# A change to a kernel

A Trainium2 kernel in raw Bass. Each change is traced through the code before it is run; then its result is given, and at the end why.

## The inputs

From the reference program:

~~~python
D_MODEL = 1024
BATCH = 1
SEQ = 512
DEPTH = 2
GRID_W = 64
CTX_LEN = 256
HEAD_DIM = 64
MIX_WIDTH = D_MODEL
ATT_WIDTH = MIX_WIDTH // 2
RET_WIDTH = MIX_WIDTH // 4
FOURIER_WIDTH = MIX_WIDTH - ATT_WIDTH - RET_WIDTH
ATT_Q_HEADS = ATT_WIDTH // HEAD_DIM
ATT_KV_HEADS = ATT_Q_HEADS // 4
ATT_GROUP = ATT_Q_HEADS // ATT_KV_HEADS
KV_WIDTH = ATT_KV_HEADS * HEAD_DIM
WINDOW = 128
BLOCK = 128
RET_HEADS = RET_WIDTH // HEAD_DIM
RET_CHUNK = 128
FOURIER_GROUPS = 4
FOURIER_DIM = FOURIER_WIDTH // FOURIER_GROUPS
PROJ_SIZES = (ATT_WIDTH, KV_WIDTH, KV_WIDTH, RET_WIDTH, RET_WIDTH, RET_WIDTH, RET_WIDTH, RET_WIDTH, FOURIER_WIDTH)
PROJ_WIDTH = ATT_WIDTH + 2 * KV_WIDTH + 5 * RET_WIDTH + FOURIER_WIDTH
D_FF = 4 * D_MODEL
N_MOD = 6
ROPE_BASE = 10000.0
EPS = 1e-6
NEG_INF = -1e30
kernel_name = 'hybrid_parallel_heads_dit_block'
_drawn_inputs = setup_inputs
def setup_inputs(seed: int = 0) -> dict:
    key = jax.random.key(seed)
    ks = jax.random.split(key, 20)
    f32 = jnp.float32
    def nrm(k, shape, scale):
        return jax.random.normal(k, shape, f32) * scale
    base_logit = jnp.asarray(np.log(2.0 ** (5 + np.arange(RET_HEADS)) - 1.0), f32)
    return {
        'x': nrm(ks[0], (BATCH, SEQ, D_MODEL), 1.0),
        'c': nrm(ks[1], (BATCH, D_MODEL), 1.0),
        'ctx': nrm(ks[2], (BATCH, CTX_LEN, D_MODEL), 1.0),
        'c_ctx': nrm(ks[3], (D_MODEL,), 1.0),
        'w_mod': nrm(ks[4], (DEPTH, D_MODEL, N_MOD * D_MODEL), 0.5 * D_MODEL ** -0.5),
        'b_mod': nrm(ks[5], (DEPTH, N_MOD * D_MODEL), 0.01),
        'norm1_g': 1.0 + nrm(ks[6], (DEPTH, D_MODEL), 0.01),
        'norm2_g': 1.0 + nrm(ks[7], (DEPTH, D_MODEL), 0.01),
        'w_in': nrm(ks[8], (DEPTH, D_MODEL, PROJ_WIDTH), D_MODEL ** -0.5),
        'w_out': nrm(ks[9], (DEPTH, MIX_WIDTH, D_MODEL), MIX_WIDTH ** -0.5),
        'q_norm_g': 1.0 + nrm(ks[10], (DEPTH, HEAD_DIM), 0.01),
        'k_norm_g': 1.0 + nrm(ks[11], (DEPTH, HEAD_DIM), 0.01),
        'attn_sink': nrm(ks[12], (DEPTH, ATT_Q_HEADS), 0.5),
        'ret_decay_logit': base_logit[None, None, :] + nrm(ks[13], (DEPTH, 2, RET_HEADS), 0.1),
        'ret_gn_g': 1.0 + nrm(ks[14], (DEPTH, RET_WIDTH), 0.01),
        'fourier_w': nrm(ks[15], (DEPTH, FOURIER_GROUPS, FOURIER_DIM, FOURIER_DIM), FOURIER_DIM ** -0.5),
        'w_ff1': nrm(ks[16], (DEPTH, D_MODEL, D_FF), D_MODEL ** -0.5),
        'w_ff2': nrm(ks[17], (DEPTH, D_FF, D_MODEL), D_FF ** -0.5),
    }
def setup_inputs(seed=0):
    import zlib
    import numpy as np
    out = dict(_drawn_inputs(seed))
    spreads = {}
    factors = {'norm1_g': 8.0,
     'norm2_g': 8.0,
     'q_norm_g': 8.0,
     'k_norm_g': 8.0,
     'attn_sink': 8.0,
     'ret_gn_g': 8.0}
    for name, (base, spread) in spreads.items():
        noise = np.random.default_rng([zlib.crc32(name.encode()), seed]).standard_normal(out[name].shape)
        drawn = base * np.exp(spread * noise) if base else spread * noise
        out[name] = jnp.asarray(drawn.astype(out[name].dtype))
    for name, factor in factors.items():
        out[name] = (out[name] * factor).astype(out[name].dtype)
    return out
~~~

## The kernel

This version passes the check below. Parts that the changes do not touch are left out, as marked.

~~~python
import concourse.bass as bass
from concourse import mybir
from contextlib import ExitStack
P = 128
D, DEPTH, LAT, CTX = 1024, 2, 512, 256
KT = D // P
NT, NL = (LAT + CTX) // P, LAT // P
COLS = LAT + CTX
HD = 64
FL, FC = LAT // 2 + 1, CTX // 2 + 1
GROUPS = [(0, 512), (512, 512), (1024, 512), (1536, 512), (2048, 256)]
DFF = 4096
# ... lines 13 to 15 left out
UP, UO, UF = 18, 8, 64
TAIL = 12
BASE = [0, UP + UO + UF + TAIL]
# ... lines 19 to 22 left out
NSA = 4
# ... lines 24 to 30 left out
TABLE = T_TMP + TMP_W
# ... lines 32 to 39 left out
def build(nc, a):
# ... lines 41 to 43 left out
    def sb(name, shape, dt=fp32):
        return stack.enter_context(nc.sbuf_tensor(name, shape, dt))
# ... lines 46 to 53 left out
    X = sb("X", [P, KT, COLS])
    (rs,), (Ahi, Alo) = overlay(
        [("ret_scratch", [P, 24, 512], fp32)],
        [("Ahi", [P, KT, COLS], f32r), ("Alo", [P, KT, COLS], f32r)])
    (Xin, rows, maskf, modst), (Zc,), (Pb, PTs, AO, klk, modat, matt, kh), (Hhi, Hlo, tmpt), (Shi, Slo), (Pq, Pk, Pr, Pg, Pu) = overlay(
        [("Xin", [P, NT, D], fp32), ("rows", [P, 2, P], fp32), ("maskf", [P, 2, P], fp32),
         ("modst", [P, NST, UE], fp32)],
        [("Zc", [P, 2, 2, CTX], fp32)],
        [("Pb", [P, 2, 640], fp32), ("PTs", [P, 2, 640], fp32), ("AO", [P, 512], fp32), ("klk", [P, NT, 512], f32r),
         ("modat", [P, NSA, UE], fp32), ("matt", [P, 2, 2, MCH], fp32), ("kh", [P, 2, COLS], f32r)],
# ... lines 64 to 67 left out
    PG = [Pq, Pk, Pr, Pg, Pu]
    (Tb, Ab, sqb, _, macc), (outs,), (_, _, scr), (qT, kT, rqT, rkT) = overlay(
        [("Tb", [P, 2, COLS], fp32), ("Ab", [P, 2, COLS], fp32), ("sqb", [P, 2, COLS], fp32), ("skip_scr", [P, COLS], fp32),
         ("macc", [P, 2, 512], fp32)],
        [("outs", [P, NL, D], fp32)],
        [("skip_q", [P, 4, COLS], fp32), ("skip_k", [P, COLS], fp32), ("scr", [P, 3, 512], fp32)],
        [("qT", [P, 4, COLS], fp32), ("kT", [P, COLS], fp32), ("rqT", [P, 2, COLS], fp32), ("rkT", [P, 2, COLS], fp32)])
    raw = sb("raw", [P, 2, UE])
    (qs,), (W3,), (modraw,) = overlay([("qs", [P, 2, 2, 4, P], f32r)], [("W3", [P, 2, UE], f32r)], [("modraw", [P, 2, UE], fp32)])
# ... lines 77 to 79 left out
    raws = [raw[:, 0, :], raw[:, 1, :], raw3]
    whis = [Whi[:, 0, :], Whi[:, 1, :], W3[:, 0, :]]
    wlos = [Wlo[:, 0, :], Wlo[:, 1, :], W3[:, 1, :]]
# ... lines 83 to 85 left out
    warm = sb("warm", [P, 1])
# ... lines 87 to 113 left out
    den = sb("den", [P, 2, 8])
    esi = sb("esi", [P, 8])
    es = sb("es", [P, 8])
# ... lines 117 to 134 stand in the diff
    mod_in = [stack.enter_context(nc.semaphore(f"mod_in{i}")) for i in range(2)]
    modat_in = [stack.enter_context(nc.semaphore(f"modat_in{i}")) for i in range(NSA)]
    modst_in = [stack.enter_context(nc.semaphore(f"modst_in{i}")) for i in range(NST)]
# ... lines 138 to 143 left out
    CW = [COLS, LAT]
    LATENT, CONTEXT, BOTH = (0, LAT), (LAT, COLS), (0, COLS)
    NORMS = [(0, 0, BOTH), (0, 1, LATENT), (0, 1, CONTEXT), (1, 0, LATENT), (1, 0, CONTEXT), (1, 1, LATENT)]
    WIDE_LOW = (3, 4)
    LIN = [0, 128]
    LIN_FF = [16, LIN[1] + 8]
    RES = [0, 88]
    RES_FF = [16, RES[1] + 8]
    HID = [0, 36]
    MOD0 = 16
    MOD1 = 53
    DFT_FIRST = [28, 101]
    MID = 33
    LATE = 41
    WALK = [[4, 5, 0, 1, 2, 3], [5, 4, 3, 2, 1, 0]]
    HPOS = [0, 2, 1, 3]
    def columns_of(span):
        return [(c0, c1, s) for c0, c1, s in ((LAT, COLS, 1), (0, LAT, 0)) if span[0] <= c0 and c1 <= span[1]]
    trs = []
# ... lines 163 to 168 stand in the diff
            for k in range(8):
                ITEMS.append((l, b, k // 2 + 4 * (k % 2), k))
    ITEM_FIRST = [0, 8 * TT[0]]
# ... lines 172 to 191 left out
        return rs[:, 14 + 2 * (t % 2) + d, :]
    def kv_at(e):
# ... lines 194 to 200 stand in the diff
        return klk[:, 3 * g:3 * g + 3, 256:512]
    NST_E = 2 * (NT - 1)
# ... lines 203 to 208 stand in the diff
    def a_lo_name(j):
        return ("a_lo_even", "a_lo_odd")[j % 2]
    def a_lo(n, j):
        return S[a_lo_name(j)], 4 * n + j // 2 + 1
    TAIL0 = UP + UO + 63
    THIRD = BASE[1] + UP + UO + 2
# ... lines 215 to 224 left out
    def raw_count(u):
        if in_tail(u):
            return (u - TAIL0) // 3 + 1 + ((TAIL0 + 1) // 2, TAIL0 // 2, 0)[slot_of(u)]
        if u == THIRD:
            return (BASE[1] - 1 - TAIL0) // 3 + 2
        return u // 2 + 1 - ((3 if u > THIRD else 2, 3)[u % 2] if u >= BASE[1] else 0)
# ... lines 231 to 263 left out
    def _(sp):
        def w_load(u, slot, dst, src, first):
            if not first:
                sp.wait_ge(S["lo_done"], (slot_before(u) if isinstance(u, int) else u - 2) + 1)
            sp.dma_start(dst, src).then_inc(raw_in[slot], 16)
        def m_load(w, slot, dst, src):
            if not isinstance(w, int) or w > MOD0 + 1:
                sp.wait_ge(S["mod_used"], w - 1 - MOD0)
            sp.dma_start(dst, src).then_inc(mod_in[slot], 16)
# ... lines 273 to 278 left out
        def proj_src(l, u):
            g, part = u // 4, u % 4
            c0, n = GROUPS[g]
# ... lines 282 to 284 left out
        def ff1_src(l, f):
            return a["w_ff1"][l].rearrange("(k p) n -> p k n", p=P)[:, :, bass.ds(f * P, P)]
# ... lines 287 to 329 left out
        def amid(i):
            if i == 0:
                sp.wait_ge(S["g_cent"], NT)
            if i >= NSA:
                sp.wait_ge(S["mod_used"], MID + i - NSA + 1 - MOD0)
            sp.dma_start(modat[:, i % NSA, :].rearrange("p (k n) -> p k n", k=2), mod_src(0, 7 + i // 4, i % 4)).then_inc(modat_in[i % NSA], 16)
# ... lines 336 to 338 left out
        for l in range(DEPTH):
            u0 = BASE[l]
            for u in range(UP):
                dst = (r2 if u < 16 else r4)((u0 + u) % 2)
                if u0 + u >= 2:
                    w_load(u0 + u, (u0 + u) % 2, dst, proj_src(l, u), False)
                if l == 0 and 4 <= u < 16:
                    beside(12 + u)
# ... lines 347 to 359 stand in the diff
                        amid(i)
                    sp.wait_ge(S["lin_ready"], 1)
# ... lines 362 to 366 left out
            uf = u0 + UP + UO
            def half(c, mod):
                for k in range(8):
# ... lines 370 to 373 left out
                    else:
                        w_load(u, slot, r4(slot), ff2_src(l, c, k - 4), False)
                    if mod:
                        slot = (MOD1 + k) % 2
                        m_load(MOD1 - 8 + c * 8 + k, slot, m2(slot), mod_src(1, c * 2 - 2 + k // 4, k % 4))
                    elif l == 0 and k < 3:
# ... lines 380 to 385 stand in the diff
            if l == 0:
                sp.wait_ge(S["lin_ready"], UO)
                tmp_load(1)
                half(0, False)
                with sp.Fori(1, 7) as c:
# ... lines 391 to 397 left out
            for i, (w, c, k) in enumerate(last):
                u = uf + 60 + i
                x = raws[slot_of(u)]
                if u == TAIL0:
                    sp.wait_ge(S["mod_evac"], 24)
                if w == 1:
# ... lines 404 to 413 stand in the diff
        nc.gpsimd.memset(ones[:, :], 1.0).then_inc(S["pool_init"], 1)
        nc.gpsimd.memset(epst[:, :], EPS).then_inc(S["pool_init"], 1)
        nc.gpsimd.memset(SD[:, :, :, :, :], 0.0).then_inc(S["sd_zero"], 1)
        def low_parts(u0, u1):
            with pool.Fori(u0 // 2, u1 // 2) as i:
                for s in range(2):
                    pool.wait_ge(S["hi_done"], i * 2 + s + 1)
                    nc.gpsimd.tensor_tensor(Wlo[:, s, :], raw[:, s, :], Whi[:, s, :], ALU.subtract).then_inc(S["lo_done"], 1)
        def low_part(u):
            pool.wait_ge(S["hi_done"], u + 1)
            nc.gpsimd.tensor_tensor(Wlo[:, u % 2, :], raw[:, u % 2, :], Whi[:, u % 2, :], ALU.subtract).then_inc(S["lo_done"], 1)
# ... lines 425 to 438 left out
        def norm(n):
            c0, c1 = NORMS[n][2]
# ... lines 441 to 443 left out
        def mid(i):
            src, acc, part, wd, w = modat[:, i % NSA, :], matt[:, i // 4], i % 4, 20 + i, MID + i - MOD0
# ... lines 446 to 451 left out
            nc.gpsimd.tensor_tensor(acc if part == 0 else macc[:, :, :], x[0], col[0], ALU.mult).then_inc(S["mid_step"], 1)
# ... lines 453 to 455 left out
                nc.gpsimd.tensor_tensor(acc, acc, macc[:, :, :], ALU.add).then_inc(S["mid_step"], 1)
                pool.wait_ge(S["mid_step"], steps[1])
            nc.gpsimd.tensor_tensor(macc[:, :, :], x[1], col[1], ALU.mult).then_inc(S["mod_step"], 3)
            pool.wait_ge(S["mod_step"], wd * 3 + 3)
            nc.gpsimd.tensor_tensor(acc, acc, macc[:, :, :], ALU.add).then_inc(S["mod_used"], 1)
# ... lines 461 to 467 left out
            nc.gpsimd.tensor_tensor(Slo[:, i, :], raw[:, u % 2, :], Shi[:, i, :], ALU.subtract).then_inc(S["lo_done"], 1)
        low_parts(0, 2)
        for l in range(DEPTH):
# ... lines 471 to 531 left out
            uf = BASE[l] + UP + UO
            if l == 0:
                pool.wait_ge(S["sc_ready"], NT)
# ... lines 535 to 540 left out
                low_part(uf + 2)
                norm(2)
                low_part(uf + 3)
                low_parts(uf + 4, uf + 60)
                for u in range(uf + 60, BASE[1] + 2):
                    pool.wait_ge(S["hi_done"], u + 1)
# ... lines 547 to 555 stand in the diff
    @blk.scalar
    def _(act):
        def hi(slot, round_, sem, value):
            act.wait_ge(raw_in[slot], round_ * 16 + 16)
            if sem is not None:
                act.wait_ge(S[sem], value)
            nc.scalar.activation(whis[slot], raws[slot], ACT.Copy).then_inc(S["hi_done"], 1)
        def hi_static(u):
            if u < UNITS:
# ... lines 565 to 572 stand in the diff
            ins.then_inc(S["act"], 1)
            act_count[0] += 1
            act.wait_ge(S["act"], act_count[0])
        def hi_stash(i):
            u = UP + 2 + i
            act.wait_ge(raw_in[u % 2], u // 2 * 16 + 16)
            if i == 0:
                act.wait_ge(S["pv_ready"], 8 * NT)
                act.wait_ge(S["aoT_ready"], NT)
# ... lines 582 to 592 stand in the diff
            act.wait_ge(S["stat_done"], n + 1)
            sums = psS[:, t0:t1] if n else ssq[:, :, 0]
            nc.scalar.activation(rstd[:, 0, t0:t1], sums, ACT.Sqrt, scale=1.0 / D, bias=epst[:, 0:1]).then_inc(S["rt_sqrt"], 1)
        def norm_hi(n, k):
            l, g, span = NORMS[n]
# ... lines 598 to 659 left out
        for l in range(DEPTH):
            u0, uf = BASE[l], BASE[l] + UP + UO
# ... lines 662 to 665 left out
            for u in range(UP):
                last_of_group = (u % 4 == 3) if u < 16 else (u == 17)
                if last_of_group:
# ... lines 669 to 671 left out
                    for j, (gg, t, w) in enumerate(tiles):
                        if gg != g:
                            continue
                        sem, value = proj_signal(l, g, t)
                        act.wait_ge(S[sem], value)
                        dst, src = PG[g][:, t, 0:w], tokbank[t][:, 0:w]
                        if g == 0:
                            dst = dst.rearrange("p (j a d) -> p a j d", j=4, a=2)
                            src = src.rearrange("p (a j d) -> p a j d", a=2, j=4)
# ... lines 681 to 683 left out
                        else:
                            nc.scalar.activation(dst, src, ACT.Silu if g == 3 else ACT.Copy).then_inc(S["p_ready"], 1)
# ... lines 686 to 697 left out
                if l == 0 and u == 9:
                    qk_root(l)
            if l == 0:
# ... lines 701 to 707 stand in the diff
                    dst, src = kT[:, :], src[:, 0:COLS]
                else:
                    dst, src = (rqT if kind == "rq" else rkT)[:, i, 0:CW[l]], src[:, 0:CW[l]]
                nc.scalar.activation(dst, src, ACT.Copy).then_inc(S["tr_evac"], 1)
            act.wait_ge(S["mod_used"], DFT_FIRST[l] + NL - MOD0)
            za = psA[:, :].rearrange("p (a b) -> p a b", a=2)
            nc.scalar.activation(zs_at(0)[:, :, 0:FL], za[:, :, 0:FL], ACT.Copy)
            nc.scalar.activation(zs_at(0)[:, :, FL:LAT], za[:, :, LAT - FL:0:-1], ACT.Copy).then_inc(S["za_evac"], 1)
            if l == 0:
                act.wait_ge(S["mod_used"], DFT_FIRST[0] + NL + 1 - MOD0)
                for s in range(2):
                    zc = psS[:, s * 512:(s + 1) * 512].rearrange("p (a b) -> p a b", a=2)
                    nc.scalar.activation(Zc[:, s, :, 0:FC], zc[:, :, 0:FC], ACT.Copy)
                    nc.scalar.activation(Zc[:, s, :, FC:CTX], zc[:, :, CTX - FC:0:-1], ACT.Copy, scale=1.0 - 2 * s).then_inc(S["zc_evac"], 1)
# ... lines 722 to 751 left out
            def attention(s):
# ... lines 753 to 774 left out
                if s >= 12 and (s - 12) % 8 == 0 and (s - 12) // 8 < TT[l]:
                    b = (s - 12) // 8
                    act.wait_ge(S["aoT_ready"], l * NT + b + 1)
                    nc.scalar.activation(Ahi[:, 0:4, b * P:(b + 1) * P], (ps6, ps7)[b % 2][:, :].rearrange("p (a b) -> p a b", a=4), ACT.Copy).then_inc(S["aoT_hi"], 1)
# ... lines 779 to 781 left out
            for i in range(3):
                retention(TT[l] + 1 + i)
                attention(i)
                if i < 2:
# ... lines 786 to 795 stand in the diff
            if l == 0:
                for u in range(UO):
# ... lines 798 to 814 left out
                hi_static(uf + 2)
                for j in range(KT):
                    norm_hi(2, j)
            else:
# ... lines 819 to 838 stand in the diff
                    if isinstance(c, int):
                        hi_static(uf + 6 + 8 * c + k)
                    else:
                        hi((uf + k) % 2, (uf + 6 + k) // 2 - past[k % 2] + c * 4, "lin_ready",
                           lin + 4 + c * 12 + (k + 1 if k < 4 else 4 + 2 * (k - 3)))
# ... lines 844 to 849 left out
            if l == 0:
# ... lines 851 to 859 left out
                for his, ms, ks in (((0, 1), (0, 1), (0, 1)), ((2,), (), (2,)), ((3,), (2, 3), (3, 4)), ((4,), (), ()), ((5,), (4, 5), (5,)), ((6, 7), (6, 7), (6, 7))):
                    for i in his:
                        hi_static(uf + 70 + i)
                    for m in ms:
                        stat_squares(4, m, S["resid_done"], RES_FF[0] + 64 + m + 1)
                    for k in ks:
                        norm_hi(3, k)
# ... lines 867 to 875 stand in the diff
        counts = {"rq_ready": NL, "rk_ready": NL}
        def link(ins, sem="dve"):
            counts[sem] = counts.get(sem, 0) + 1
            ins.then_inc(S[sem], 1)
            dve.wait_ge(S[sem], counts[sem])
        def bc(ap, axis, shape):
            return ap.unsqueeze(axis).to_broadcast(shape)
        def mod_op(used, w, wd, part, src, acc, kk, s):
            new = part == 0 and kk == 0
            if not new:
# ... lines 886 to 888 left out
                else:
                    dve.wait_ge(S["mod_step"], wd * 3 + (kk and s + 1))
# ... lines 891 to 893 left out
            else:
                ins = V.scalar_tensor_tensor(out=acc[:, s, :], in0=src[:, kk * MCH:(kk + 1) * MCH], scalar=col,
# ... lines 896 to 901 left out
        def mod_unit_lat(used, w, wd, part, src, acc):
# ... lines 903 to 905 left out
            else:
                dve.wait_ge(used, w)
                ins = V.scalar_tensor_tensor(out=acc[:, 0, :], in0=src[:, 0:MCH], scalar=col[:, 0], in1=acc[:, 0, :], op0=ALU.mult, op1=ALU.add)
# ... lines 909 to 928 left out
        def norm_low(n, j):
            l, k, span = NORMS[n]
# ... lines 931 to 935 left out
        def norm_full(n, j):
            l, k, span = NORMS[n]
# ... lines 938 to 956 left out
        def sq_add(n, m):
            c0, c1 = NORMS[n][2]
# ... lines 959 to 965 left out
            link(V.tensor_tensor(lgt[:, 0, 0:8], x, lgt[:, 0, 8:16], ALU.max), "prep_lg")
            link(V.tensor_scalar(lgt[:, 3, 8:16], x, 0.0, None, ALU.min))
        def prep_gains(l):
# ... lines 969 to 979 left out
            link(V.tensor_tensor(lgt[:, 3, 0:8], lgt[:, 3, 8:16], lgt[:, 2, 0:8], ALU.subtract), "prep_lg")
            for s in range(2):
                src = lgt[64 * s:64 * s + 64, 3, 0:8].rearrange("p (d q s) -> p d q s", d=2, s=2)
                link(V.tensor_copy(lgp[64 * s:64 * s + 64, :, :], src[:, :, :, s]), "prep_lg")
# ... lines 984 to 987 left out
                link(V.tensor_tensor(decay[:, d, :, :], decay[:, d, :, :], bc(m, 1, [P, 4, P]), ALU.mult), "prep_dm")
# ... lines 989 to 996 left out
        link(V.tensor_copy(bmodT[:, :, :].rearrange("p a b -> p (a b)"), ps7[:, 0:96]), "par_ready")
        link(V.tensor_copy(parT[:, :], ps7[:, 96:144]), "par_ready")
# ... lines 999 to 1039 left out
        for l in range(DEPTH):
# ... lines 1041 to 1174 left out
            def attention(s):
# ... lines 1176 to 1199 left out
                at = 12 if s == n_items + 4 else 13
# ... lines 1201 to 1217 left out
            def hidden(f, hpar, k, span):
                c0, c1 = span
                dve.wait_ge(S["relu_done"], f + 1)
                V.tensor_tensor(Ab[:, k % 2, c0:c1], Tb[:, k % 2, c0:c1], Tb[:, k % 2, c0:c1], ALU.mult).then_inc(S["h_full"], 1)
                dve.wait_ge(S["h_hi"], f + 1)
                V.tensor_tensor(Hlo[:, hpar, k, c0:c1], Ab[:, k % 2, c0:c1], Hhi[:, hpar, k, c0:c1], ALU.subtract).then_inc(S["h_lo"], 1)
            lin, hid = LIN_FF[l], HID[l]
# ... lines 1225 to 1325 left out
            else:
                with dve.Fori(0, 3) as cc:
                    half(cc * 2, 0, 0)
                    half(cc * 2 + 1, 1, 0)
# ... lines 1330 to 1338 stand in the diff
        def tr(out, in_, n=P):
            return nc.tensor.transpose(out, in_, ident[0:n, 0:n])
        def mod_sums(used, w, wd, acc, streams=2, banks=(ps6[:, :], ps7[:, :])):
            pe.wait_ge(used, w + 1)
            pe.wait_ge(S["mod_step"], wd * 3 + 3)
# ... lines 1344 to 1346 left out
            last.then_inc(S["modp_ready"], 1)
        def token_tiles(n):
            return range(NORMS[n][2][0] // P, NORMS[n][2][1] // P)
        def token_sums(n, squares, first, last_):
            ts = token_tiles(n)
# ... lines 1352 to 1364 stand in the diff
                last = tr(ps6[:, t * P:(t + 1) * P] if t < NL else ps7[:, (t - NL) * P:(t - NL + 1) * P], rstd[:, 1, t:t + 1].to_broadcast([P, P]))
            last.then_inc(S["rb_ready"], 1)
        def fourier_weights(l):
            pe.wait_ge(S["tmp_in"], 96 * (l + 1))
            for s in range(2):
# ... lines 1370 to 1375 stand in the diff
        pe.wait_ge(S["consts_in"], 6 * 16)
        tr(ps7[:, 0:96], rows[0:96, 0, :], 96).then_inc(S["rows_T"], 1)
        tr(ps7[:, 96:144], rows[0:48, 1, :], 48).then_inc(S["rows_T"], 1)
        pe.wait_ge(S["csil_ready"], 1)
        maccs = [macc[:, :, :], Tb[:, :, 0:MCH]]
        def first_mod(i):
# ... lines 1382 to 1386 left out
            last.then_inc(S["mod_pe"], 1)
        def turn_row(c):
            pe.wait_ge(S["row_copied"], c + 1)
# ... lines 1390 to 1415 left out
        for l in range(DEPTH):
            u0, uf = BASE[l], BASE[l] + UP + UO
# ... lines 1418 to 1420 left out
            for u in range(UP):
# ... lines 1422 to 1426 left out
                uu = u0 + u
                pe.wait_ge(S["lo_done"], uu + 1)
                here = [(t, w) for gg, t, w in tiles if gg == g]
                for t, w in here:
# ... lines 1431 to 1440 left out
                    for kk in range(nk):
# ... lines 1442 to 1452 left out
                        first, fin = part == 0 and kk == 0, part == parts - 1 and kk == nk - 1
# ... lines 1454 to 1465 left out
                for c in ([u // 4 + 3] if l == 0 and u in (7, 11, 15) else []):
                    pe.wait_ge(S["prep_wd"], 2)
                    pe.wait_ge(S["mod_evac"], c)
                    mod_sums(S["mod_used"], 4 * c + 3 - MOD0, 4 * c - 5, maccs[c % 2])
# ... lines 1470 to 1478 stand in the diff
                        last = tr(dst[:, q * P:(q + 1) * P], Pq[:, i, q * P:(q + 1) * P])
                elif kind == "k":
                    pe.wait_ge(S["k_ready"], tb[1] + NT)
                    for t in range(NT):
                        last = tr(dst[:, t * P:(t + 1) * P], Pk[:, t, 0:P])
                else:
                    pe.wait_ge(S["rq_ready"], tb[2] + NL)
                    pe.wait_ge(S["rk_ready"], tb[3] + NL)
                    for t in range(TT[l]):
# ... lines 1488 to 1500 stand in the diff
                        last = mm(kv_at(e)[:, q * P:(q + 1) * P], kz_at(e)[:, q * P:(q + 1) * P], Pr[:, t, 256 + q * P:256 + (q + 1) * P], start=True, stop=True)
                    if e % 2:
                        last.then_inc(S["kv_ready"], 1)
# ... lines 1504 to 1522 stand in the diff
                            last = mm(psS[:, s * 512 + c * 256:s * 512 + c * 256 + FC], Pu[:, NL + k, c * P:(c + 1) * P], tab[:, s, k, :],
                                      start=(k == 0), stop=(k == 1))
                last.then_inc(S["mod_used"], 1)
# ... lines 1526 to 1528 left out
            pe.wait_ge(S["prep_wd"], 2 * l + 2)
# ... lines 1530 to 1541 left out
            def retention(s):
                if s < TT[l]:
# ... lines 1544 to 1549 left out
                    for h in range(4):
                        q = slice(64 * (h % 2), 64 * (h % 2) + 64)
                        c0 = 512 * (h % 2) + P * (h // 2)
                        last = mm(pair[t % 2][:, c0:c0 + P], rkT[q, h // 2, tc], rqT[q, h // 2, tc], start=True, stop=True)
                    last.then_inc(S["sc_ready"], 1)
                if 1 <= s < TT[l] + 1:
                    t, r = s - 1, l * NT + s - 1
                    pe.wait_ge(S["md_ready"], 2 * r + 2)
                    for d in range(2):
                        for h in range(4):
                            c0 = (t % 2) * 512 + d * 256 + h * HD
# ... lines 1561 to 1563 left out
                if s < TT[l]:
# ... lines 1565 to 1570 left out
                    for d in range(2):
                        for q in range(2):
                            c0 = (t % 2) * 512 + d * 256 + q * P
# ... lines 1574 to 1582 left out
            def attention(s):
# ... lines 1584 to 1593 left out
                if s < n_items:
# ... lines 1595 to 1600 left out
                    dst = pair[it % 2]
# ... lines 1602 to 1653 left out
            def tile(dst, weights, offs, hi_, lo_, span, opens=True, closes=True):
                for i, off in enumerate(offs):
                    wh, wl = weights[0][:, off:off + P], weights[1][:, off:off + P]
                    first, fin = opens and i == 0, closes and i == len(offs) - 1
                    for wt, x, f, e in ((wh, hi_, first, False), (wh, lo_, False, False), (wl, hi_, False, fin)):
                        for c0, c1, _ in reversed(columns_of(span)):
                            last = mm(dst[:, c0:c1], wt, x[:, i, c0:c1], start=f, stop=e)
                return last
            def slots(u):
                return whis[slot_of(u)], wlos[slot_of(u)]
            def mixer_weights(u):
                return slots(u0 + UP + u) if l or u < 2 else (Shi[:, u - 2, :], Slo[:, u - 2, :])
            k8 = [k * P for k in range(KT)]
            rows_all, lin, res, hid = (0, CW[l]), LIN_FF[l], RES_FF[l], HID[l]
# ... lines 1668 to 1673 left out
            for u in range(2):
                pe.wait_ge(S["lo_done"], u0 + UP + u + 1)
# ... lines 1676 to 1678 left out
                mixed(u, slice(4, 8))
            pe.wait_ge(S["aoT_lo"], l * NT + TT[l])
            for u in range(UO):
# ... lines 1682 to 1687 stand in the diff
                if l == 0 and u < 2:
                    pe.wait_ge(S["mod_evac"], 7 + u)
                    mod_sums(S["mod_used"], MID - MOD0 + 4 * u + 3, 20 + 4 * u + 3, matt[:, u])
                if l == 0 and u == 5:
                    pe.wait_ge(S["mod_evac"], 9)
                    mod_sums(S["mod_used"], LATE - MOD0 + 3, 31, macc)
            if l == 0:
                for u in range(UO):
                    if u >= 2:
                        pe.wait_ge(S["resid_done"], 8 + u - 1)
                    tile(pair[u % 2], mixer_weights(u), k8, Ahi, Alo, CONTEXT).then_inc(S["lin_ready"], 1)
                    if u == 1:
                        stats(1)
                    if u == 2:
# ... lines 1702 to 1709 stand in the diff
                pe.wait_ge(*a_lo(n, k))
                for i in range(1 + l):
                    last = tile(pair[i], slots(uf + i), k8[k:k + 1], Ahi[:, k:k + 1], Alo[:, k:k + 1], LATENT, k == 0, k == KT - 1)
                    if k == KT - 1:
                        last.then_inc(S["lin_ready"], 1)
# ... lines 1715 to 1718 left out
            for k in range(1 + l, 4):
                uu = uf + k
                pe.wait_ge(S["lo_done"], uu + 1)
# ... lines 1722 to 1727 stand in the diff
                    pe.wait_ge(*a_lo(2, KT - 1))
                    pe.wait_ge(S["mod_evac"], 10)
                    mod_sums(S["mod_used"], LATE - MOD0 + 7, 35, macc)
            if l == 0:
                for k in range(KT):
                    pe.wait_ge(*a_lo(2, k))
            def ff2(c, par, k, uu, slot, span):
                pe.wait_ge(S["lo_done"], uu + 1)
                for o in range(2):
                    m = 2 * k + o
                    if m < 2:
                        pe.wait_ge(S["relu_done"], hid + c * 4 + 7 + m)
                    else:
                        pe.wait_ge(S["resid_done"], res + c * 8 + m - 1)
                    if m == 0:
                        pe.wait_ge(S["h_lo"], hid + c * 4 + 4)
                    offs = [i * 256 + o * P for i in range(CHUNK)]
                    tile(pair[m % 2], (Whi[:, slot, :], Wlo[:, slot, :]), offs, Hhi[:, par], Hlo[:, par], span).then_inc(S["lin_ready"], 1)
            def half(c, par, streams, span=rows_all):
                for k in range(8):
                    uu = uf + 4 + c * 8 + k
# ... lines 1749 to 1754 left out
                        tile(pair[k % 2], (Whi[:, slot, :], Wlo[:, slot, :]), k8, Ahi, Alo, rows_all).then_inc(S["lin_ready"], 1)
# ... lines 1756 to 1765 left out
            if l == 0:
# ... lines 1767 to 1771 left out
                for k in range(4):
                    uu = uf + 60 + k
# ... lines 1774 to 1778 left out
                    tile(pair[k % 2], slots(uu), k8, Ahi, Alo, CONTEXT).then_inc(S["lin_ready"], 1)
# ... lines 1780 to 1783 left out
                for k in range(4):
                    uu = uf + 64 + k
# ... lines 1786 to 1791 left out
                        tile(pair[o], slots(uu), offs[o], Hhi[:, 1], Hlo[:, 1], LATENT).then_inc(S["lin_ready"], 1)
                for k in range(4):
                    for i in range(2):
                        uu = uf + 68 + 2 * k + i
# ... lines 1796 to 1810 left out
            else:
# ... lines 1812 to 1815 left out
                for k in range(4):
                    uu = uf + 60 + k
                    pe.wait_ge(S["lo_done"], uu + 1)
                    for o in range(2):
                        m = 2 * k + o
                        pe.wait_ge(S["resid_done"], res + 56 + m - 1)
                        if m == 0:
# ... lines 1823 to 1835 stand in the diff
    f = np.float32
    i = np.arange(P)
    tab = np.zeros((P, TABLE), f)
    tab[:, T_ID:T_ID + P] = np.eye(P)
# ... lines 1840 to 1891 left out
~~~

## The check

Each version is built for the chip and then run in the instruction-level simulator with its race detector on. The run must end, and the outputs must be finite and agree with the reference within bounds. A version can fail by a data race, a semaphore race, a deadlock, NaN or inf, wrong values, a read of memory that it has not written, or a refusal by the build. The simulator fills memory that was never written with NaN and refuses most reads of bytes that still belong to an earlier tile. The race detector takes semaphore waits and drains, with what follows from them, as order. Queue order serves between TensorE's matmuls and transposes, except in the row-tile case below; on another engine it does not order a compute instruction's write after an earlier compute instruction's read, whatever the distance. It also counts as data races, when nothing orders them, two engines on one PSUM bank and 32-partition quadrant, reads included; two matmuls from different row tiles of one tiling mode into one bank and quadrant; and two Pool instructions in which different Q7 cores both read or both write the same 16 partitions, the cores being counted from each operand's start partition. A wait on an engine's compute instruction covers its earlier compute instructions. Most reads of SBUF or PSUM bytes last written under another tensor's name are refused, padding included.

## Change 1, to the kernel above

~~~diff
--- before.py
+++ after.py
@@ -117,18 +117,20 @@
     gst = sb("gst", [P, 3, 4, 8])
     vm = sb("vm", [P, NT, 4])
     epst = sb("epst", [P, 1])
+    dft3 = sb("dft3", [P, 2 * FL])
+    spare = sb("spare", [P, 2])
     def pb(name, n):
         return stack.enter_context(nc.psum_tensor(name, [P, n], fp32))
     psA, psB, psS = pb("psA", 1024), pb("psB", 1024), pb("psS", 1024)
     pair = [psA, psB]
     ps6, ps7 = pb("ps6", 512), pb("ps7", 512)
     tokbank = [psA[:, 0:512], psA[:, 512:1024], psB[:, 0:512], psB[:, 512:1024], psS[:, 0:512], psS[:, 512:1024]]
-    names = """consts_in late_in xa_in xb_in mid_step row_copied row_turned tmp_in stored rows_T par_ready csil_ready mod_pe mod_first mod_used mod_step modp_ready mod_red mod_evac xT_ready x_ready
+    names = """consts_in late_in xa_in xb_in third_hi third_lo mid_step dft_in row_copied row_turned tmp_in stored rows_T par_ready csil_ready mod_pe mod_first mod_used mod_step modp_ready mod_red mod_evac xT_ready x_ready
         stat_sq stat_done sq_sum rt_sqrt rstd_ready rb_ready dve a_full a_hi a_lo_even a_lo_odd hi_done lo_done unit_done proj_ready p_ready qk_var qk_sqrt
         q_ready k_ready rq_ready rk_ready tr_ready tr_evac za_evac zb_evac zc_evac y_ready y_hi y_lo
         kz_ready kv_ready st_ready sc_ready md_ready sd_zero xq_ready gg_ready rot_step ret_ready g_cent g_sq g_gate g_var g_sqrt g_inv v_sum v_ready ro_ready rT_ready rT_hi rT_lo
         kq_hi kl_ready kl_zero qb_hi qb_lo s_ready s_max s_exp pt_ready pt_evac pv_ready es_in es_out ao_ready aoT_ready aoT_hi aoT_lo
-        lin_ready relu_done h_full h_hi h_lo resid_done prep_lg prep_e prep_act prep_w prep_wd prep_dm out_T out_a out_d
+        lin_ready relu_done h_full h_hi h_lo resid_done prep_lg prep_e prep_act prep_w prep_wd prep_dm out_T out_a
         act pool_init mask_ready""".split()
     S = {n: stack.enter_context(nc.semaphore(n)) for n in names}
     raw_in = [stack.enter_context(nc.semaphore(f"raw_in{i}")) for i in range(3)]
@@ -163,6 +165,8 @@
     for l in range(DEPTH):
         trs.append([("q", t) for t in range(TT[l])] + [("k", 0)] + [(k, p) for k in ("rq", "rk") for p in range(2)])
     TR_FIRST = [0, len(trs[0])]
+    def turn_bank(j):
+        return (psA, psB, psS)[j % 3]
     ITEMS = []
     for l in range(DEPTH):
         for b in range(TT[l]):
@@ -194,7 +198,15 @@
         bank = (ps6[:, :], ps7[:, :], psS[:, 0:512], psS[:, 512:1024])[e // 2 % 4]
         return bank[:, (e % 2) * 256:(e % 2) * 256 + 256]
     def mod_loads(w):
-        return (w - MOD0) // 2 + 1 - (4 if w >= LATE else 0)
+        return (w - MOD0) // 2 + 1 - ((4 if w % 2 else 5) if w >= LATE else 0)
+    def dft_home(l, k):
+        return dft3[:, :] if k == 2 else modraw[:, (DFT_FIRST[l] + k % 3) % 2, :]
+    def dft_wait(engine, l, k):
+        w = DFT_FIRST[l] + k % 3
+        if k == 2:
+            engine.wait_ge(S["dft_in"], 16 * (l + 1))
+        else:
+            engine.wait_ge(mod_in[w % 2], 16 * (mod_loads(w) + k // 3))
     def thirds(x):
         return x.rearrange("p (a n) -> p a n", a=3)
     def kl_at(g):
@@ -203,6 +215,8 @@
     Q_TR = [TR_FIRST[l] + TT[l] + 3 for l in range(DEPTH)]
     def norm_at(j):
         return (Tb, Ab)[j // 2 % 2][:, j % 2, :]
+    OUT_PARTS = ((0, 3), (3, 6), (6, 7), (7, 8))
+    out_banks = [psS[:, 0:512], psS[:, 512:1024], ps6[:, :], ps7[:, :]]
     sq_sums = Ab[:, 0, :]
     sq_flat = sqb[:, :, :].rearrange("p a b -> p (a b)")
     sq_junk, mod_row = sq_flat[:, 0:D], sq_flat[0:2, D:D + MCH]
@@ -347,13 +361,20 @@
             wo = a["w_out"][l].rearrange("(k p) n -> p k n", p=P)
             for u in range(2):
                 w_load(u0 + UP + u, (u0 + UP + u) % 2, r8((u0 + UP + u) % 2), wo[:, :, u * P:(u + 1) * P], False)
-            for k in range(NL):
-                w = DFT_FIRST[l] + k
-                m_load(w, w % 2, modraw[:, w % 2, 0:2 * FL], a["dft_lat"][k])
-            if l == 0:
-                w = DFT_FIRST[l] + NL
-                m_load(w, w % 2, modraw[:, w % 2, 0:4 * FC], a["dft_ctx"])
+            w = DFT_FIRST[l]
+            for k in range(2):
+                m_load(w + k, (w + k) % 2, dft_home(l, k)[:, 0:2 * FL], a["dft_lat"][k])
+            if l:
+                sp.wait_ge(S["mod_used"], DFT_FIRST[0] + 3 - MOD0)
+            sp.dma_start(dft3[:, :], a["dft_lat"][2]).then_inc(S["dft_in"], 16)
+            for k in range(3, NL + (l == 0)):
+                sp.wait_ge(S["mod_used"], w + k - 3 + 1 - MOD0)
+                src = a["dft_lat"][k] if k < NL else a["dft_ctx"]
+                sp.dma_start(dft_home(l, k)[:, 0:2 * FL if k < NL else 4 * FC], src).then_inc(mod_in[(w + k % 3) % 2], 16)
             for u in range(2, UO):
+                if l and u == 3:
+                    sp.wait_ge(S["sc_ready"], NT + NL)
+                    w_load(THIRD, 2, raws[2].rearrange("p (k n) -> p k n", k=8), ff1_src(l, 2), False)
                 w_load(u0 + UP + u, (u0 + UP + u) % 2, r8((u0 + UP + u) % 2), wo[:, :, u * P:(u + 1) * P], False)
                 if l == 0 and u == 3:
                     for i in range(8):
@@ -380,6 +401,8 @@
                         late(9 + k)
             for k in range(4):
                 slot = slot_of(uf + k)
+                if uf + k == THIRD:
+                    continue
                 w_load(uf + k, slot, raws[slot].rearrange("p (k n) -> p k n", k=8), ff1_src(l, k), False)
                 if l == 0 and k:
                     late(5 + k)
@@ -404,10 +427,10 @@
                     w_load(u, slot_of(u), x.rearrange("p (k n) -> p k n", k=8), ff1_src(l, k), False)
                 else:
                     w_load(u, slot_of(u), x.rearrange("p (k n) -> p k n", k=4), ff2_src(l, c, k), False)
-        for t in range(NL):
-            sp.wait_ge(S["out_a"] if t % 2 == 0 else S["out_d"], t // 2 + 1)
-            sp.dma_start(a["out"][0, t * P:(t + 1) * P, :], outs[:, t, :]).then_inc(S["stored"], 16)
-        sp.wait_ge(S["stored"], 16 * NL)
+        for m0, m1 in OUT_PARTS:
+            sp.wait_ge(S["out_a"], m1)
+            sp.dma_start(a["out"][0].rearrange("(t p) d -> p t d", p=P)[:, :, m0 * P:m1 * P], outs[:, :, m0 * P:m1 * P]).then_inc(S["stored"], 16)
+        sp.wait_ge(S["stored"], 16 * len(OUT_PARTS))
     @blk.gpsimd
     def _(pool):
         nc.gpsimd.memset(WCS[:, :, :, :], 0.0).then_inc(S["pool_init"], 1)
@@ -547,9 +570,12 @@
                     i = slot_of(u)
                     nc.gpsimd.tensor_tensor(wlos[i], raws[i], whis[i], ALU.subtract).then_inc(S["lo_done"], 1)
             else:
-                low_parts(uf - UO + 2, uf + 2)
+                low_parts(uf - UO + 2, uf - UO + 4)
+                pool.wait_ge(S["third_hi"], 1)
+                nc.gpsimd.tensor_tensor(wlos[2], raws[2], whis[2], ALU.subtract).then_inc(S["third_lo"], 1)
+                low_parts(uf - UO + 4, uf + 2)
                 pool.wait_ge(S["hi_done"], THIRD + 1)
-                nc.gpsimd.tensor_tensor(wlos[2], raws[2], whis[2], ALU.subtract).then_inc(S["lo_done"], 1)
+                nc.gpsimd.memset(spare[:, 0:1], 0.0).then_inc(S["lo_done"], 1)
                 norm(5)
                 low_part(uf + 3)
                 low_parts(uf + 4, UNITS)
@@ -565,8 +591,6 @@
                 sem, value = unit_through(slot_before(u)) if u >= 2 else (None, 0)
                 if u == TAIL0:
                     sem, value = "mod_used", MOD1 + 48 - MOD0
-                if u == THIRD:
-                    sem, value = "lin_ready", LIN[1] + 1
                 hi(slot_of(u), raw_count(u) - 1, sem, value)
         act_count = [0]
         def link(ins):
@@ -582,11 +606,11 @@
             nc.scalar.activation(Shi[:, i, :], raw[:, u % 2, :], ACT.Copy).then_inc(S["hi_done"], 1)
         def stat_squares(n, m, ready, value):
             c0, c1 = NORMS[n][2]
+            if m == KT - 1 and c0 == 0:
+                link(nc.scalar.activation(warm[:, :], epst[:, :], ACT.Sqrt))
             act.wait_ge(ready, value)
             if m >= 2:
                 act.wait_ge(S["sq_sum"], 5 * n - 5 + (1 if m == 2 else m - 2))
-            if m == KT - 1 and c0 == 0:
-                link(nc.scalar.activation(warm[:, :], epst[:, :], ACT.Sqrt))
             nc.scalar.activation(sqb[:, m % 2, c0:c1], X[:, m, c0:c1], ACT.Square).then_inc(S["stat_sq"], 1)
         def norm_root(n):
             t0, t1 = NORMS[n][2][0] // P, NORMS[n][2][1] // P
@@ -701,7 +725,7 @@
                 act.wait_ge(S["rk_ready"], NL)
             for j, (kind, i) in enumerate(trs[l]):
                 act.wait_ge(S["tr_ready"], TR_FIRST[l] + j + 1)
-                src = pair[(TR_FIRST[l] + j) % 2]
+                src = turn_bank(j)
                 if kind == "q":
                     dst, src = qT[:, :, i * P:(i + 1) * P], src[:, 0:512].rearrange("p (a b) -> p a b", a=4)
                 elif kind == "k":
@@ -786,10 +810,14 @@
                     y_high(i)
             for s in range(3, n_items + 5):
                 attention(s)
-            def relu(f, hpar, p, k, value, span, at=0):
+            def relu(f, hpar, p, k, value, span, at=0, later=False):
                 c0, c1 = span
                 act.wait_ge(S["lin_ready"], value)
                 nc.scalar.activation(Tb[:, k % 2, c0:c1], pair[p][:, at + c0:at + c1], ACT.Relu).then_inc(S["relu_done"], 1)
+                if not later:
+                    hidden_hi(f, hpar, k, span)
+            def hidden_hi(f, hpar, k, span):
+                c0, c1 = span
                 act.wait_ge(S["h_full"], f + 1)
                 nc.scalar.activation(Hhi[:, hpar, k, c0:c1], Ab[:, k % 2, c0:c1], ACT.Copy).then_inc(S["h_hi"], 1)
             first, lin, hid = (0, CW[l]) if l else LATENT, LIN_FF[l], HID[l]
@@ -819,20 +847,27 @@
                 for u in range(UO):
                     if u < 7:
                         hi_static(u0 + UP + u + 2)
+                    if u == 1:
+                        act.wait_ge(raw_in[2], raw_count(THIRD) * 16)
+                        act.wait_ge(S["lin_ready"], LIN[1] + 1)
+                        nc.scalar.activation(whis[2], raws[2], ACT.Copy).then_inc(S["third_hi"], 1)
                     if u >= 1:
                         stat_squares(5, u - 1, S["resid_done"], RES[1] + u)
                 stat_squares(5, 7, S["resid_done"], RES[1] + 8)
                 hi_static(uf + 1)
                 norm_root(5)
-                hi_static(THIRD)
+                nc.scalar.activation(spare[:, 1:2], epst[:, :], ACT.Copy).then_inc(S["hi_done"], 1)
                 for k in range(KT):
                     norm_hi(5, k)
             for k in range(4):
                 if l == 0 and k or k == 3:
                     hi_static(uf + k + 2)
-                elif l and k < 2:
+                relu(hid + k, 0, k % 2, k, lin + k + 1, first, LAT if l == 0 and k >= 2 else 0, l == 1 and k < 2)
+                if l and k < 2:
                     hi_static(uf + k + 3)
-                relu(hid + k, 0, k % 2, k, lin + k + 1, first, LAT if l == 0 and k >= 2 else 0)
+                if l and k == 1:
+                    hidden_hi(hid, 0, 0, first)
+                    hidden_hi(hid + 1, 0, 1, first)
             past = ((0, 0), (3, 3))[l]
             def half(c, par):
                 for k in range(8):
@@ -867,9 +902,9 @@
             else:
                 for k in range(4):
                     hi_static(uf + 62 + k)
-        for t in (0, 2):
-            act.wait_ge(S["out_T"], t + 1)
-            nc.scalar.activation(outs[:, t, :], pair[0][:, :], ACT.Copy).then_inc(S["out_a"], 1)
+        for m in range(KT):
+            act.wait_ge(S["out_T"], m + 1)
+            nc.scalar.activation(outs[:, :, m * P:(m + 1) * P], out_banks[m % 4].rearrange("p (t d) -> p t d", t=NL), ACT.Copy).then_inc(S["out_a"], 1)
     @blk.vector
     def _(dve):
         V = nc.vector
@@ -1330,9 +1365,6 @@
                 half(6, 0, 0)
                 for m in range(KT):
                     resid(1, 5, m, m % 2, lin + 88 + m + 1, LATENT)
-        for t in (1, 3):
-            dve.wait_ge(S["out_T"], t + 1)
-            V.tensor_copy(outs[:, t, :], pair[1][:, :]).then_inc(S["out_d"], 1)
     @blk.tensor
     def _(pe):
         mm = nc.tensor.matmul
@@ -1352,13 +1384,17 @@
             for t in ts:
                 ins = mm(psS[:, t:t + 1], squares[:, t * P:(t + 1) * P], ones[:, :], start=(first and t == ts[0]), stop=(last_ and t == ts[-1]))
             return ins
-        def stats(n):
+        def stats_first(n):
             pe.wait_ge(S["sq_sum"], 5 * n)
             token_sums(n, sq_sums, True, False)
             pe.wait_ge(S["stat_sq"], 8 * n - 1)
             token_sums(n, sqb[:, 0], False, False)
+        def stats_last(n):
             pe.wait_ge(S["stat_sq"], 8 * n)
             token_sums(n, sqb[:, 1], False, True).then_inc(S["stat_done"], 1)
+        def stats(n):
+            stats_first(n)
+            stats_last(n)
         def spread(n):
             pe.wait_ge(S["rstd_ready"], n + 1)
             for t in token_tiles(n):
@@ -1370,6 +1406,13 @@
                 for q in range(2):
                     last = mm(ps7[:, (2 * s + q) * HD:(2 * s + q + 1) * HD], tmpt[:, TMP_C + s * P:TMP_C + (s + 1) * P], fw[:, q, :], start=True, stop=True)
             last.then_inc(S["prep_w"], 1)
+        def turn_out(m):
+            pe.wait_ge(S["resid_done"], RES_FF[1] + 56 + m + 1)
+            if m >= 4:
+                pe.wait_ge(S["out_a"], m - 3)
+            for t in range(NL):
+                last = tr(out_banks[m % 4][:, t * P:(t + 1) * P], X[:, m, t * P:(t + 1) * P])
+            last.then_inc(S["out_T"], 1)
         def keep_clock(bank, n):
             for i in range(n):
                 mm(bank[:, 0:512], Whi[:, 0, 0:P], Whi[:, 0, 0:512], start=True, stop=True)
@@ -1470,9 +1513,9 @@
             pe.wait_ge(S["p_ready"], max(v for (ll, _, _), v in evac_index.items() if ll == l))
             tb = [[0, 0, 0, 0], [NT, NT, NL, NL]][l]
             for j, (kind, i) in enumerate(trs[l]):
-                if TR_FIRST[l] + j >= 2:
-                    pe.wait_ge(S["tr_evac"], TR_FIRST[l] + j - 1)
-                dst = pair[(TR_FIRST[l] + j) % 2]
+                if j >= 3:
+                    pe.wait_ge(S["tr_evac"], TR_FIRST[l] + j - 2)
+                dst = turn_bank(j)
                 if kind == "q":
                     pe.wait_ge(S["q_ready"], tb[0] + i + 1)
                     for q in range(4):
@@ -1488,13 +1531,14 @@
                         src = Pk[:, t, 256 + i * P:256 + (i + 1) * P] if kind == "rq" else Pr[:, t, i * P:(i + 1) * P]
                         last = tr(dst[:, t * P:(t + 1) * P], src)
                 last.then_inc(S["tr_ready"], 1)
-            pe.wait_ge(S["tr_evac"], TR_FIRST[l] + len(trs[l]))
             def key_values(e0, e1):
                 for e in range(e0, e1):
                     t = WALK[e % 2][e // 2]
                     pe.wait_ge(S["kz_ready"], l * NST_E + e + 1)
                     if e == 0:
                         pe.wait_ge(S["v_ready"], (l + 1) * NT)
+                    if e == 4:
+                        pe.wait_ge(S["tr_evac"], TR_FIRST[l] + 9)
                     if e >= 8:
                         pe.wait_ge(S["st_ready"], 4 * (l * NST_E + 2 * (e // 2 - 4) + 2))
                     for q in range(2):
@@ -1504,19 +1548,19 @@
             if l == 0:
                 pe.wait_ge(S["mod_evac"], 7)
             key_values(0, 8)
+            pe.wait_ge(S["tr_evac"], TR_FIRST[l] + len(trs[l]))
             for k in range(NL):
-                w = DFT_FIRST[l] + k
-                pe.wait_ge(mod_in[w % 2], 16 * mod_loads(w))
+                dft_wait(pe, l, k)
+                tab = dft_home(l, k)
                 for s in range(2):
                     for c in range(2):
-                        last = mm(pair[s][:, c * 512:c * 512 + FL], Pu[:, k, c * P:(c + 1) * P], modraw[:, w % 2, s * FL:(s + 1) * FL],
+                        last = mm(pair[s][:, c * 512:c * 512 + FL], Pu[:, k, c * P:(c + 1) * P], tab[:, s * FL:(s + 1) * FL],
                                   start=(k == 0), stop=(k == NL - 1))
                 last.then_inc(S["mod_used"], 1)
             if l == 0:
-                w = DFT_FIRST[0] + NL
-                pe.wait_ge(mod_in[w % 2], 16 * mod_loads(w))
+                dft_wait(pe, 0, NL)
                 pe.wait_ge(S["st_ready"], 4 * 8)
-                tab = modraw[:, w % 2, 0:4 * FC].rearrange("p (s k n) -> p s k n", s=2, k=2)
+                tab = dft_home(0, NL)[:, 0:4 * FC].rearrange("p (s k n) -> p s k n", s=2, k=2)
                 for s in range(2):
                     for c in range(2):
                         for k in range(2):
@@ -1682,6 +1726,11 @@
                 pe.wait_ge(S["lo_done"], u0 + UP + u + 1)
                 if u < 2:
                     mixed(u, slice(0, 4)).then_inc(S["lin_ready"], 1)
+                elif l and u == 7:
+                    pe.wait_ge(S["resid_done"], RES[1] + 6)
+                    tile(pair[1], mixer_weights(7), k8[0:7], Ahi[:, 0:7], Alo[:, 0:7], LATENT, True, False)
+                    stats_first(5)
+                    tile(pair[1], mixer_weights(7), k8[7:8], Ahi[:, 7:8], Alo[:, 7:8], LATENT, False, True).then_inc(S["lin_ready"], 1)
                 else:
                     pe.wait_ge(S["resid_done"], RES[l] + u - 1)
                     tile(pair[u % 2], mixer_weights(u), k8, Ahi, Alo, LATENT).then_inc(S["lin_ready"], 1)
@@ -1702,8 +1751,12 @@
                         pe.wait_ge(S["mod_evac"], 10)
                         spread(1)
             else:
-                stats(5)
+                keep_clock(ps7, 4)
+                stats_last(5)
+                keep_clock(ps7, 2)
                 spread(5)
+                pe.wait_ge(S["lo_done"], uf + 2)
+                keep_clock(ps7, 6)
             n = (1, 5)[l]
             pe.wait_ge(S["lo_done"], uf + (2 if l else 1))
             for k in range(KT):
@@ -1722,6 +1775,8 @@
                 if l and k >= 2:
                     pe.wait_ge(S["relu_done"], hid + k - 1)
                 out = pair[k % 2][:, LAT:2 * LAT] if l == 0 and k >= 2 else pair[k % 2]
+                if uu == THIRD:
+                    pe.wait_ge(S["third_lo"], 1)
                 tile(out, slots(uu), k8, Ahi, Alo, LATENT).then_inc(S["lin_ready"], 1)
                 if l == 0 and k == 2:
                     pe.wait_ge(*a_lo(2, KT - 2))
@@ -1823,13 +1878,9 @@
                             pe.wait_ge(S["h_lo"], hid + 32)
                         offs = [i * 256 + o * P for i in range(CHUNK)]
                         tile(pair[m % 2], slots(uu), offs, Hhi[:, 1], Hlo[:, 1], LATENT).then_inc(S["lin_ready"], 1)
-        pe.wait_ge(S["resid_done"], RES_FF[1] + 64)
-        for t in range(NL):
-            if t >= 2:
-                pe.wait_ge(S["out_a"] if t % 2 == 0 else S["out_d"], t // 2)
-            for m in range(KT):
-                last = tr(pair[t % 2][:, m * P:(m + 1) * P], X[:, m, t * P:(t + 1) * P])
-            last.then_inc(S["out_T"], 1)
+                        if m:
+                            turn_out(m - 1)
+        turn_out(KT - 1)
     stack.close()
 def tables():
     import numpy as np
~~~

### Trace

1. The hunks, in order.
 - New SBUF `dft3` and `spare`; new semaphores `third_hi`, `third_lo`, `dft_in`; `out_d` goes.
 - `turn_bank` rotates the transposes over psA, psB, psS.
 - `mod_loads`, `dft_home`, `dft_wait` recount and rehome the DFT tables.
 - `OUT_PARTS` and `out_banks` (psS halves, ps6, ps7) are added.
 - SP: DFT loads change, THIRD is loaded at layer 1 `u == 3` and skipped later, stores go out by column ranges.
 - Pool: THIRD's low part moves earlier, with a `spare` memset in its old place.
 - ScalarE: the THIRD wait leaves `hi_static`, `warm` moves, `turn_bank` is read, relu is split from `hidden_hi`, `third_hi` is added, and ScalarE alone evacuates the outputs.
 - VectorE: its output copies go.
 - TensorE: stats are split, `turn_out` and `keep_clock` calls are added, and `tr_evac` waits move.

2. DFT counts. In layer 0, w=28 gives k=0 slot 0 and k=1 slot 1; k=2 goes to `dft3`; k=3 reuses slot 0 and k=4 slot 1. Earlier units 16..27 put six loads in each slot. `mod_loads(28)` = 7 and `mod_loads(29)` = 7, and `k // 3` makes 8 for k=3 and 4. Afterwards w=41 gives 25//2+1-4 = 9 and w=42 gives 13+1-5 = 9; eight loads precede each, so the split 4/5 is right. Layer 1: w=101 gives 43-4 = 39, w=102 gives 44-5 = 39, k=3 gives 40.

3. DFT overwrites. k=3 waits for `mod_used` 28+1-16 = 13, the increment of k=0; k=4 waits for 14. `dft3` in layer 1 waits for 15, layer 0's k=2. `dft_in` is awaited at 16 and then 32, and the second load starts only after the first reader. Does a later `m_load` collide? w=41 waits for 24 and w=42 for 25, both past 17, the fifth DFT use. These close.

4. Transposes. For j >= 3 the wait is `TR_FIRST[l] + j - 2`, so j=3 waits for j=0's evacuation, the same bank pair. For j < 3 the projection banks, psS included, are covered by the `p_ready` maximum. Does `key_values` write psS too early? e=4 uses bank e//2 = 2, psS. psS transposes are j=2,5,8 in both lists (lengths 11 and 9), and e==4 waits for `TR_FIRST[l] + 9`, the j=8 evacuation. DFT output into `pair` still waits for all evacuations.

5. THIRD's raw load. THIRD = 102+26+2 = 130, slot 2. Its prior low part is covered by `w_load`'s `lo_done`. `raw3` is defined in left-out lines; the size and the `mod_evac` 24 wait at TAIL0 fit `macc`, whose bytes start at float 5376 of the overlay, where `rkT` starts. The added wait is `sc_ready` NT+NL = 10, raised after the last score matmul, the last printed reader of `rkT`. SP blocks there, yet retention needs no `w_out` unit 3, so no cycle arises in the printed lines.

6. THIRD's conversion. ScalarE waits for `raw_in[2]` at `raw_count` = 12//3+2 = 6, times 16, and for `lin_ready` 129, the first mixer matmul, after the attention readers of `qs` that W3 overlays on the TensorE queue. Pool writes `wlos[2]` after `third_hi`. `low_parts(122,124)` is i=61, units 122 and 123; ScalarE has issued both by u==1, before `third_hi`. `low_parts(124,130)` does 124..129. Placeholder counts: ScalarE's hi for 129 gives 130, the `spare[:, 1:2]` copy 131; Pool waits for THIRD+1 = 131 and its memset makes `lo_done` 131. The two `spare` columns differ and nobody reads them. TensorE waits for `lo_done` 131 and `third_lo` 1 before reading slot 2.

7. `keep_clock(ps7, 4)` reads `Whi[:, 0]`. Could ScalarE be writing unit 128 there? TensorE's `lo_done` covers only unit 127. But `stats_first(5)` waits for `stat_sq` 39, the square of m=6, which ScalarE issues after `hi_static(128)`; a wait covers its earlier instructions. The next slot-0 writer is 132, held by slot reuse behind unit 128's matmuls, after every `keep_clock`. On ps7, the attention evacuations are closed by the `aoT_lo` wait, and `spread(5)` for the latent tiles writes ps6 only.

8. Split stats. At u=7, `tile` covers seven K-parts in pair[1] without closing, then stats in psS, then the eighth K-part. Different banks, so no `first_mm` clears the other: the Trainium skill's PSUM page confines that clear to one bank and the written quadrants. `stats_first` needs `sq_sum` 25. ScalarE's `m - 2` pattern gives the fifth sum as the consumption of square 5. Could that depend on u=7's `lin_ready`? Square 5 needs residual 5, and square 6 residual 6, from u=6, already issued. VectorE's ordering of `sq_add` against residual 7 stands in left-out lines; if it lagged by two, a cycle would follow, but nothing printed shows that.

9. Relu split. Layer 1: relu 0, hi 131, relu 1, hi 132, then both `hidden_hi`. Relu 0 and 1 use Tb halves 0 and 1. VectorE waits for `h_hi` before moving on, and nothing that ScalarE awaits between (`lin_ready` of units 128 and 129, raw loads) needs it. Relu 2 rewrites Tb[:, 0] after `hidden_hi` observed `h_full` of k=0, so the read of Tb is ordered.

10. Output. `turn_out(m-1)` after tile m waits for `resid_done` 96+56+m, that is residual m-1, whose tile came earlier. m=4 waits for `out_a` 1, the evacuation of its bank; m=7 waits for 4. ScalarE reaches the copies after hi of uf+63, which needs only tiles already issued. `outs` overlays Tb, Ab and part of sqb. ScalarE's own earlier Ab reads are not ordered by its queue, but VectorE waited for `h_hi` before Hlo, TensorE waited for `h_lo`, and `resid_done` then `out_T` come later, so the chain holds. Final residual tiles read Hhi and Hlo, not Tb. psS, ps6 and ps7 have no other reader then.

11. Stores. The ranges wait for `out_a` 3, 6, 7, 8, and each column slice over all four tiles is written under the name `outs` before its DMA. `stored` ends at 64 = 16 * 4, what SP awaits. SBUF grows by 2056+8 bytes, small; three semaphores come and one goes. `warm` moved ahead of waits writes only `warm`.

12. Weighing. No printed line yields a race, a wrong count or a missing writer. The riskiest new access is the early `raw3` load over `rkT`, closed by `sp.wait_ge(S["sc_ready"], NT + NL)`; the next is `Whi[:, 0]` in `keep_clock`, closed by the `stat_sq` wait. The residual doubt is VectorE's unseen `sq_add` order against the u=7 split, which would show as a deadlock. The version is expected to pass.

Verdict before the run: it passes the check (chance of passing: 83 in 100).

### Result

The version passed the check. It also gave the right result on a Trainium2 chip.

## Why change 1 passed

A near version read memory that it had not written, or went out of bounds:

~~~text
RuntimeError: Attempt to read data for sbuf tensor rkT (id: 44) accessed memory that's potentially conflicting with
  - macc (line 51, 
~~~

From that version to this one:

~~~diff
--- before.py
+++ after.py
@@ -374,4 +374,5 @@
             for u in range(2, UO):
                 if l and u == 3:
+                    sp.wait_ge(S["sc_ready"], NT + NL)
                     w_load(THIRD, 2, raws[2].rearrange("p (k n) -> p k n", k=8), ff1_src(l, 2), False)
                 w_load(u0 + UP + u, (u0 + UP + u) % 2, r8((u0 + UP + u) % 2), wo[:, :, u * P:(u + 1) * P], False)
~~~

The riskiest place is the early load of `THIRD` into `raws[2]` at layer 1, `u == 3`. In the printed overlay `macc` starts after `Tb`, `Ab`, `sqb` and `skip_scr` (3 × 1536 + 768 = 5376 floats), and `rkT` after `qT`, `kT` and `rqT` (3072 + 768 + 1536 = 5376). They share bytes. The lines that define `raw3` are left out, but the message pairs `rkT` with `macc`, so `raws[2]` likely lies in `macc`.

The line that keeps order is `sp.wait_ge(S["sc_ready"], NT + NL)`. Layer 0 raises `sc_ready` six times and layer 1 four, each on the last score matmul of a tile that reads `rkT`. At 10 every printed `rkT` reader is complete.

The near version differs only by that line. There the DMA could land while score matmuls still had to read `rkT`; the simulator refused the read. The message names the tensors but not the reading instruction, which is likely a score matmul in `retention`. The deciding rule comes from the check: most reads of SBUF or PSUM bytes last written under another tensor's name are refused. On a chip the unwaited load would likely corrupt the scores; not run.

The trace in hindsight. The forecast was right. Step 5 decided it: it placed `macc` and `rkT` both at float 5376 and named the `sc_ready` wait of 10, which the near version's message confirms. Recounted: `mod_loads` gives 7, 7, 9, 9, 39, 39; `THIRD` is 130; `raw_count` is 6; `lo_done` reaches 131; `stat_sq` 39 is square 6; `stored` ends at 64.

Step 5 rested on left-out lines for `raw3`; the message supports it by naming `macc`. Step 8's doubt about VectorE's unseen `sq_add` order is settled by the pass: no deadlock occurred, in the simulator or on the chip. Step 10's claim that psS, ps6 and ps7 have no other reader also rested partly on left-out lines; the passing check found no conflict.

To carry over. When a load is moved earlier into a buffer that overlays other tensors, compute the offsets of both names and check that the issuing queue waits for the last reader of the old name, besides the slot's own reuse wait.
